# A change to a kernel

A Trainium2 kernel in raw Bass. Each change is traced through the code before it is run; then its result is given, and at the end why.

## The inputs

From the reference program:

~~~python
D_MODEL = 1024
BATCH = 1
SEQ = 128
DEPTH = 2
DEC_BATCH = 1
DEC_SEQ = 256
PAST_LEN = 128
GRID_W = 64
HEAD_DIM = 64
NA_HEADS = 4
NA_WIDTH = NA_HEADS * HEAD_DIM
NA_WIN_ROWS = 8
NA_WIN_COLS = 16
NA_QBLK_COLS = 16
NA_KBLK_COLS = NA_QBLK_COLS + NA_WIN_COLS
SC_WIDTH = 256
DA_HEADS = 4
DA_DIM = 64
DA_QK_WIDTH = 2 * DA_HEADS * DA_DIM
DA_V_WIDTH = DA_HEADS * 2 * DA_DIM
MIX_WIDTH = NA_WIDTH + SC_WIDTH + DA_V_WIDTH
IN_WIDTH = 3 * NA_WIDTH + 3 * SC_WIDTH + 2 * DA_QK_WIDTH + DA_V_WIDTH
IN_SPLITS = (NA_WIDTH, 2 * NA_WIDTH, 3 * NA_WIDTH,
             3 * NA_WIDTH + SC_WIDTH, 3 * NA_WIDTH + 2 * SC_WIDTH, 3 * NA_WIDTH + 3 * SC_WIDTH,
             3 * NA_WIDTH + 3 * SC_WIDTH + DA_QK_WIDTH, 3 * NA_WIDTH + 3 * SC_WIDTH + 2 * DA_QK_WIDTH)
QBLK = 128
ROPE_BASE = 10000.0
N_EXPERTS = 16
N_EXPERT_GROUPS = 4
EXPERTS_PER_GROUP = N_EXPERTS // N_EXPERT_GROUPS
TOP_K = 2
D_EXPERT = 256
DEEPNORM_ALPHA = (2 * DEPTH) ** 0.25
LN_EPS = 1e-5
def setup_inputs(seed: int = 0) -> dict:
    key = jax.random.key(seed)
    def nrm(i, shape, std):
        return jax.random.normal(jax.random.fold_in(key, i), shape, jnp.float32) * std
    D = D_MODEL
    return {
        "x_prompt": nrm(0, (BATCH, SEQ, D), 1.0),
        "x_sample": nrm(1, (DEC_BATCH, DEC_SEQ, D), 1.0),
        "cache_na_k": nrm(2, (DEC_BATCH, DEPTH, PAST_LEN, NA_HEADS, HEAD_DIM), 1.0),
        "cache_na_v": nrm(3, (DEC_BATCH, DEPTH, PAST_LEN, NA_HEADS, HEAD_DIM), 1.0),
        "cache_da_k": nrm(4, (DEC_BATCH, DEPTH, PAST_LEN, 2 * DA_HEADS, DA_DIM), 1.0),
        "cache_da_v": nrm(5, (DEC_BATCH, DEPTH, PAST_LEN, DA_HEADS, 2 * DA_DIM), 1.0),
        "c": nrm(6, (DEC_BATCH, D), 1.0),
        "c_ctx": nrm(7, (D,), 1.0),
        "w_mod": nrm(8, (DEPTH, D, 6 * D), 0.5 * D ** -0.5),
        "b_mod": nrm(9, (DEPTH, 6 * D), 0.02),
        "w_in": nrm(10, (DEPTH, D, IN_WIDTH), D ** -0.5),
        "na_rel_bias": nrm(11, (DEPTH, NA_HEADS, 2 * NA_WIN_ROWS - 1, 2 * NA_WIN_COLS - 1), 0.1),
        "sc_conv_w": nrm(12, (DEPTH, 3, SC_WIDTH), 3 ** -0.5),
        "sc_conv_b": nrm(13, (DEPTH, SC_WIDTH), 0.02),
        "da_lambda": nrm(14, (DEPTH, 4, DA_DIM), 0.1),
        "da_norm_g": 1.0 + nrm(15, (DEPTH, 2 * DA_DIM), 0.02),
        "w_out": nrm(16, (DEPTH, MIX_WIDTH, D), DEEPNORM_BETA * MIX_WIDTH ** -0.5),
        "ln1_g": 1.0 + nrm(17, (DEPTH, D), 0.02),
        "ln1_b": nrm(18, (DEPTH, D), 0.02),
        "w_router": nrm(19, (D, N_EXPERTS), D ** -0.5),
        "b_router": nrm(20, (N_EXPERTS,), 0.01),
        "moe_w1": nrm(21, (DEPTH, N_EXPERTS, D, D_EXPERT), D ** -0.5),
        "moe_w3": nrm(22, (DEPTH, N_EXPERTS, D, D_EXPERT), D ** -0.5),
        "moe_w2": nrm(23, (DEPTH, N_EXPERTS, D_EXPERT, D), DEEPNORM_BETA * D_EXPERT ** -0.5),
        "ln2_g": 1.0 + nrm(24, (DEPTH, D), 0.02),
        "ln2_b": nrm(25, (DEPTH, D), 0.02),
    }
def setup_inputs(seed=0):
    import zlib
    import numpy as np
    out = dict(_drawn_inputs(seed))
    spreads = {}
    factors = {'cache_na_k': 7.546,
     'cache_na_v': 6.631,
     'na_rel_bias': 64.0,
     'sc_conv_b': 30.94,
     'da_lambda': 4.216,
     'da_norm_g': 28.77,
     'b_router': 2.704}
    for name, (base, spread) in spreads.items():
        noise = np.random.default_rng([zlib.crc32(name.encode()), seed]).standard_normal(out[name].shape)
        drawn = base * np.exp(spread * noise) if base else spread * noise
        out[name] = __import__('jax').numpy.asarray(drawn.astype(out[name].dtype))
    for name, factor in factors.items():
        out[name] = (out[name] * factor).astype(out[name].dtype)
    return out
~~~

## The kernel

This version passes the check below. Parts that the changes do not touch are left out, as marked.

~~~python
from contextlib import ExitStack
import numpy as np
import concourse.bass as bass
from concourse import mybir
ALU = mybir.AluOpType
ACT = mybir.ActivationFunctionType
AX = mybir.AxisListType
F32 = mybir.dt.float32
BF16 = mybir.dt.bfloat16
U32 = mybir.dt.uint32
P = 128
D = 1024
KC = D // P
DEPTH = 2
TILES = 3
# ... lines 16 to 19 left out
NA_HEADS = 4
DH = 64
E = 16
GROUPS = 4
DE = 256
HALF = 64
PAIRS = E // 2
BLOCKS = (2 * T // HALF + E - 1 + T // HALF) // 2
EXPERT = 6144
UP = 4096
BUFS = 4
# ... lines 31 to 38 left out
T_FIRST, T_ACTIVE, T_COUNT, T_START, T_LAST, T_NONE, T_BLOCKS, T_WHO = 0, 1, 2, 3, 11, 12, 13, 21
STAGES = PAIRS + 1
# ... lines 41 to 47 left out
V_COL = {"dav": 0, "nav": 512}
# ... lines 49 to 52 left out
SLOT_BANK = {"A": 0, "B": 2, "C": 4, "D": 6, "E": 7}
STEPS = [("da", h, t) for h in range(DA_HEADS) for t in range(TILES)] + \
        [("na", h, t) for h in range(NA_HEADS) for t in range(TILES)]
# ... lines 56 to 63 stand in the diff
            jobs.append((("proj", proj), "BCA"[proj % 3]))
            proj += 1
            if piece in ("dak", "daq"):
                if proj >= 2:
# ... lines 68 to 74 stand in the diff
        if i + 2 < N_STEPS:
            jobs.append((("score", i + 2), "ABC"[(i + 2) % 3]))
# ... lines 77 to 91 left out
    turn, plan = {s: 0 for s in SLOT_BANK}, {}
    for name, slot in jobs:
        assert name not in plan, name
        plan[name] = (slot, turn[slot])
        turn[slot] += 1
    return plan, turn
def hybrid_step_kernel(nc, walls, experts_in, x_in, cond_in, cache_in, bias_in, conv_in, lam_in, lamc_in, gain_in,
                       ln_in, router_in, brouter_in, bmod_in, bmod1_in, const_in,
                       y_prompt, y_sample, new_na_k, new_na_v, new_da_k, new_da_v):
    plan, turns = psum_plan()
# ... lines 102 to 104 left out
    with ExitStack() as ctx:
        def sb(name, shape, dt=F32):
            return ctx.enter_context(nc.sbuf_tensor(name, shape, dt))
        def sem(name):
            return ctx.enter_context(nc.semaphore(name))
        big = sb("big", [P, RING * ITEM + 2 * TILES * D + 4608])
        ring = big[:, 0:RING * ITEM].rearrange("p (s n) -> p s n", s=RING)
        expert_w = big[:, 0:BUFS * EXPERT]
# ... lines 113 to 119 left out
        cache = sb("cache", [P, 1536])
        bias = attn[:, 0:1536].rearrange("p (h s c) -> p h s c", h=NA_HEADS, s=6)
# ... lines 122 to 125 left out
        ln_b = sb("ln_b", [P, 2, D])
        wide = sb("wide", [P, 1280])
        mrow = sb("mrow", [P, 4, 256])
        bmod1 = sb("bmod1", [P, DEPTH, 2, KC])
        modT = sb("modT", [P, 2, 2, KC])
# ... lines 131 to 133 left out
        lamv = sb("lamv", [P, 4, 64])
        lamc = sb("lamc", [P, 2])
        lams = sb("lams", [P, 8])
# ... lines 137 to 142 left out
        kout = cache[:, 0:768]
# ... lines 144 to 149 left out
        mxs = sb("mxs", [P, 3, 2])
# ... lines 151 to 159 stand in the diff
        sel = v_sb[:, :, :].rearrange("p a b -> p (a b)").bitcast(BF16)[:, 0:2 * TILES * P]\
# ... lines 161 to 167 left out
        tabu = sb("tabu", [P, 37], U32)
        gates = sb("gates", [P, 2, TILES])
# ... lines 170 to 176 left out
        xn = act_a
        h2 = shared[:, 0:3072].rearrange("p (t d) -> p t d", t=TILES)
        mix = tail[:, 0:TILES * D].rearrange("p (c t) -> p c t", c=8)
        hT = act_b.rearrange("p (k t) -> p k t", k=KC)
        kT = shared[:, 0:3072].rearrange("p (c t) -> p c t", c=6)
# ... lines 182 to 188 left out
        fetched = [shared[:, 1024 * i:1024 * i + 1024] for i in range(6)]
        arrived = [sem(f"arrived{s}") for s in range(RING)]
        ring_free = sem("ring_free")
        full = {s: sem(f"full_{s}") for s in SLOT_BANK}
        free = {s: sem(f"free_{s}") for s in SLOT_BANK}
        dve_done, act_done, pool_done = sem("dve_done"), sem("act_done"), sem("pool_done")
        cond_in_s, const_in_s, x_in_s, layer_in_s = sem("cond_in"), sem("const_in"), sem("x_in"), sem("layer_in")
        bmod_in_s = sem("bmod_in")
        ln_in_s = sem("ln_in")
        cond_exp, cond_ready = sem("cond_exp"), sem("cond_ready")
# ... lines 199 to 209 stand in the diff
        max_ready, prob_ready, av_done = sem("max_ready"), sem("prob_ready"), sem("av_done")
        ms_ready, rms_ready, on_ready, mix_sc = sem("ms_ready"), sem("rms_ready"), sem("on_ready"), sem("mix_sc")
# ... lines 212 to 218 stand in the diff
        xT_full, xT_ready, up_full, up_exp, hid_ready, hidT_full, hidT_ready, down_full, yo_ready, yo_stored = (
            sem(n) for n in ("xT_full", "xT_ready", "up_full", "up_exp", "hid_ready", "hidT_full", "hidT_ready",
                             "down_full", "yo_ready", "yo_stored"))
        filled = sem("filled")
        silu_step = sem("silu_step")
        pick_in = [sem(f"pick_in{i}") for i in range(6)]
        x_out = sem("x_out")
        def bank(name, n=1):
            b = SLOT_BANK[plan[name][0]]
            return psum[:, b:b + n, :] if n > 1 else psum[:, b, :]
        def claim(eng, L, name):
            slot, turn = plan[name]
            eng.wait_ge(free[slot], L * turns[slot] + turn + 1)
        def produced(ins, name):
            ins.then_inc(full[plan[name][0]], 1)
        def await_product(eng, L, name):
            slot, turn = plan[name]
            eng.wait_ge(full[slot], L * turns[slot] + turn + 1)
        def read_out(ins, name):
            ins.then_inc(free[plan[name][0]], 1)
# ... lines 239 to 241 left out
        def before_last(L):
            return L.with_bounds(min_val=0, max_val=DEPTH - 2)
# ... lines 244 to 248 left out
            def link(ins):
                at[0] += 1
                ins.then_inc(done, 1)
                eng.wait_ge(done, at[0])
# ... lines 253 to 257 left out
        passed = {e: sem(f"passed_{e}") for e in ("sp", "pe", "act", "pool")}
        def stop_here(eng, name):
            eng.sem_inc(passed[name], 1)
        block = ctx.enter_context(nc.Block())
        @block.sync
        def _(sp):
            for s in range(RING):
                sp.dma_start(ring[:, s, :], walls[s]).then_inc(arrived[s], 16)
            with sp.Fori(0, DEPTH) as L:
# ... lines 267 to 278 left out
                with sp.If(L < DEPTH - 1):
                    fill(before_last(L), NEXT0 // RING)
                sp.wait_ge(table_ready, L + 1)
# ... lines 282 to 304 stand in the diff
                pe.wait_ge(arrived[j % RING], (L * (ITEMS // RING) + (j // RING + 2)) * 16)
                return ring[:, j % RING, :]
            def transposes(name, n, src):
                out = bank(name, 2).rearrange("p a b -> p (a b)") if n > 4 else bank(name)
                for k in range(n):
                    ins = pe.transpose(out[:, k * P:(k + 1) * P], src(k), ident)
                produced(ins, name)
# ... lines 312 to 415 left out
            def router_T(L, t):
                pe.wait_ge(h2_ready, 3 * L + t + 1)
                claim(pe, L, ("h2T", t))
                transposes(("h2T", t), KC, lambda k: h2[:, t, :].rearrange("p (a k) -> p a k", k=KC)[:, :, k])
# ... lines 420 to 433 left out
            def up(L, i, w):
                pe.wait_ge(xT_ready, i + L + 1)
                pe.wait_ge(hid_ready, i)
                for k in range(KC):
                    for h in range(2):
                        ins = pe.matmul(psD[HALF * h:HALF * h + HALF, :],
                                        xT[:, k * P + HALF * h:k * P + HALF * h + HALF],
                                        w[h][:, 2 * DE * k:2 * DE * k + 2 * DE],
                                        start=(k == 0), stop=(k == KC - 1), skip_group_check=True)
                ins.then_inc(up_full, 1)
# ... lines 444 to 459 left out
            def buffers(odd):
                return [expert_w[:, q * EXPERT:(q + 1) * EXPERT] for q in (2 * odd, 2 * odd + 1)]
            def stage(L, two, odd):
                w, last_w = buffers(odd), buffers(1 - odd)
                load = lambda at, low, high: pe.value_load(tabu[0:1, bass.ds(two * 2 + (at + odd), 1)], min_val=low, max_val=high)
# ... lines 465 to 488 stand in the diff
                pe.sem_inc(s, 1)
            pe.wait_ge(cond_ready, 2)
            first_mods(first_item)
            pe.wait_ge(const_in_s, 80)
# ... lines 493 to 503 stand in the diff
                    await_read(pe, L, ("hT", t))
                proj = 0
                for n, (piece, half_n) in enumerate(PIECES):
                    w = item(L, W_IN0 + n).rearrange("p (k n) -> p k n", k=KC)
                    jobs = TILES if piece in V_COL else 2
                    for j in range(jobs):
# ... lines 510 to 524 left out
                        if piece in ("dak", "daq"):
                            if proj >= 2:
# ... lines 527 to 532 stand in the diff
                transposes("kout", 6, lambda c: kT[:, c, 0:P])
# ... lines 534 to 552 left out
                with pe.If(L < DEPTH - 1):
                    claim(pe, L, ("logit", 0))
                    first_mods(lambda j: item(L, NEXT0 + j))
                router_T(L, 0)
                with pe.If(L < DEPTH - 1):
                    claim(pe, L, ("logit", 1))
                    first_mods_T(L + 1)
                router(L, 0)
                router_T(L, 1)
                with pe.If(L < DEPTH - 1):
                    pe.wait_ge(mod1_ready, L + 2)
                    stop_here(pe, "pe")
                router(L, 1)
                router_T(L, 2)
                router(L, 2)
                pe.wait_ge(mask_ready, L + 1)
                claim(pe, L, "place")
                place = bank("place")
# ... lines 571 to 587 left out
                first = pe.value_load(tabu[0:1, T_FIRST:T_FIRST + 1], min_val=1, max_val=BLOCKS * DEPTH + 1)
                tokens_T(L, first)
                with pe.Fori(0, PAIRS // 2) as two:
                    for odd in range(2):
                        stage(L, two, odd)
# ... lines 593 to 598 stand in the diff
        @block.scalar
# ... lines 600 to 607 stand in the diff
            for t in range(TILES):
                act.dma_start(x[:, t, :], x_in[t]).then_inc(x_in_s, 16)
# ... lines 610 to 615 left out
            act.activation(conds[:, 0, :, :], condv[:, :, :], ACT.Exp, scale=-1.0).then_inc(cond_exp, 1)
            for s in (xT_ready, up_exp, hidT_ready):
                act.sem_inc(s, 1)
# ... lines 619 to 635 stand in the diff
                        name = ("proj", proj)
                        await_product(act, L, name)
# ... lines 638 to 642 left out
                        else:
                            ins = act.activation(qT[:, QCH[piece] + 2 * half_n + j, :], bank(name)[:, 0:T], copy,
# ... lines 645 to 650 stand in the diff
                act.dma_start(new_da_k[L], kout[:, 0:512]).then_inc(state_out, 16)
                act.dma_start(new_na_k[L], kout[:, 512:768]).then_inc(state_out, 16)
                act.dma_start(new_da_v[L], v_sb[:, 0, 0:512]).then_inc(state_out, 16)
                act.dma_start(new_na_v[L], v_sb[:, 0, 512:768]).then_inc(state_out, 16)
# ... lines 655 to 708 left out
                def h2T_out(t):
                    name = ("h2T", t)
                    await_product(act, L, name)
                    read_out(act.activation(hT[:, :, t * P:(t + 1) * P],
                                            bank(name, 2).rearrange("p a (b q) -> p (a b) q", q=P), copy), name)
                    act.wait_ge(h2_ready, 3 * L + t + 1)
                    act.dma_start(h2_d[t * P:(t + 1) * P, :], h2[:, t, :]).then_inc(h2_stored, 16)
                def logit_exps(t):
                    name = ("logit", t)
                    await_product(act, L, name)
                    read_out(act.activation(rt[:, 0, t * E:(t + 1) * E], bank(name)[:, 0:E], ACT.Exp, scale=-1.0), name)
                def post_norm(t):
                    normalise(L, 3 + 2 * t, x[:, t, :], x[:, t, :])
                def pre_norm(t):
                    normalise(L, 4 + 2 * t, x[:, t, :], h2[:, t, :])
                post_norm(0)
                pre_norm(0)
                post_norm(1)
                pre_norm(1)
                h2T_out(0)
                post_norm(2)
                logit_exps(0)
                h2T_out(1)
                pre_norm(2)
                logit_exps(1)
                h2T_out(2)
                logit_exps(2)
                act.wait_ge(table_ready, L + 1)
                stop_here(act, "act")
                first = act.value_load(tabu[0:1, T_FIRST:T_FIRST + 1], min_val=1, max_val=BLOCKS * DEPTH + 1)
# ... lines 739 to 761 left out
                with act.If(count > 1):
                    with act.Fori(1, count) as j:
                        up_exps(first + j)
                        tokens_out(first + j + 1)
# ... lines 766 to 773 stand in the diff
            act.wait_ge(x_out, 48)
            act.wait_ge(state_out, 64 * DEPTH + 16)
        @block.vector
        def _(dve):
            restart, link = chain(dve, dve_done)
            tt, ts, stt = dve.tensor_tensor, dve.tensor_scalar, dve.scalar_tensor_tensor
            def norm_stats(L, n, src):
                for half_n in range(2):
# ... lines 782 to 787 stand in the diff
                    dve.wait_ge(bmod_in_s, 64 * (L + 1))
                await_product(dve, L, name)
                link(tt(mrow[:, v - 2, :], bank(name)[:, 0:256], mrow[:, v - 2, :], ALU.add))
                dve.sem_inc(free[plan[name][0]], 1)
# ... lines 792 to 802 left out
            link(ts(conds[:, 1, :, :], conds[:, 0, :, :], 1.0, None, ALU.add))
# ... lines 804 to 809 stand in the diff
            dve.tensor_copy(constb[:, 2 * P:3 * P], wide[:, P:2 * P]).then_inc(constb_ready, 1)
# ... lines 811 to 815 left out
            def first_mods_out(layer, b):
# ... lines 817 to 823 left out
                dve.wait_ge(mod1_biased, layer + 1)
# ... lines 825 to 849 stand in the diff
                    src = (kT[:, c, :] if c < 4 else qT[:, c - 4, :])[:, P:P + LAT]
# ... lines 851 to 929 left out
                def gain_bias(t):
                    link(tt(x[:, t, :], x[:, t, :], ln_b[:, 0, :], ALU.mult))
                    link(tt(x[:, t, :], x[:, t, :], ln_b[:, 1, :], ALU.add))
                    dve.sem_inc(gained, 1)
                def first_residual(t):
                    name = ("y", t)
                    await_product(dve, L, name)
                    ins = tt(wide[:, 0:D], bank(name, 2).rearrange("p a b -> p (a b)"), gate_b[:, min(t, 1), :], ALU.mult)
                    read_out(ins, name)
                    await_read(dve, L, name)
# ... lines 940 to 950 stand in the diff
                first_residual(0)
                first_gain(0)
                dve.wait_ge(mod2_in, 16 * (L + 1))
                modulate(0)
                first_residual(1)
                first_gain(1)
                with dve.If(L < DEPTH - 1):
                    first_mods_rows(L + 1)
                first_residual(2)
                modulate(1)
                with dve.If(L < DEPTH - 1):
                    first_mods_out(L + 1, bmod1[:, bass.ds(before_last(L) + 1, 1), :, :].rearrange("p u v k -> p (u v) k"))
                first_gain(2)
                modulate(2)
                def v16(n):
                    return rt[:, n, :]
                def v44(n):
# ... lines 968 to 1046 left out
                t16 = lambda n: rt[:, n, :].rearrange("p (t e) -> p t e", t=TILES)
# ... lines 1048 to 1052 left out
                for a, who in ((0, 14), (1, 13)):
                    link(tt(v16(3), v16(0), v16(who), ALU.mult))
# ... lines 1055 to 1062 stand in the diff
                link(dve.tensor_reduce(st[:, 14:20], over, AX.X, ALU.add))
                link(stt(st[:, 8:14], st[:, 14:20], float(HALF), st[:, 8:14], ALU.mult, ALU.add))
# ... lines 1065 to 1077 left out
                for part in range(2):
                    for t in range(TILES):
                        ins = ts(where[:, t::TILES, part, :], blk[:, t::TILES, :],
# ... lines 1081 to 1086 stand in the diff
                read_out(tt(gidx[:, :], src[:, 0:COLS], pair[:, 0, 0:COLS], ALU.add), "index")
                first = dve.value_load(tabu[0:1, T_FIRST:T_FIRST + 1], min_val=1, max_val=BLOCKS * DEPTH + 1)
                count = dve.value_load(tabu[0:1, T_COUNT:T_COUNT + 1], min_val=1, max_val=BLOCKS)
                with dve.Fori(0, count) as j:
# ... lines 1091 to 1098 left out
                    dve.wait_ge(hidT_full, i)
# ... lines 1100 to 1133 stand in the diff
                pool.dma_start(lamv[:, :, :], lam_in[l].partition_broadcast(P)).then_inc(layer_in_s, 16)
                pool.dma_start(lamc[:, :], lamc_in[l].partition_broadcast(P)).then_inc(layer_in_s, 16)
                pool.dma_start(gain[:, :], gain_in[l].partition_broadcast(P)).then_inc(layer_in_s, 16)
                pool.dma_start(bias[:, :, :, :], bias_in[l]).then_inc(layer_in_s, 16)
# ... lines 1138 to 1153 stand in the diff
                                   .broadcast_to([P, 6 * NA_HEADS, GRID_W]), ALU.add).then_inc(bias_ready, 1)
                with pool.If(L < 1):
                    pool.wait_ge(ln_in_s, 16)
# ... lines 1157 to 1180 left out
                first = pool.value_load(tabu[0:1, T_FIRST:T_FIRST + 1], min_val=1, max_val=BLOCKS * DEPTH + 1)
                count = pool.value_load(tabu[0:1, T_COUNT:T_COUNT + 1], min_val=1, max_val=BLOCKS)
                with pool.Fori(0, count + 1) as j:
# ... lines 1184 to 1186 left out
                    pool.wait_ge(gcol_ready, i + 1)
                    stop_here(pool, "pool")
                    pool.indirect_dma_start(xg, None, h2_d[:, :],
                                            bass.IndirectOffsetOnAxis(gcol[:, 0:1], 0)).then_inc(xg_in, 16)
                pool.wait_ge(xT_ready, first + count + L + 1)
                pool.wait_ge(yo_stored, (first + count) * 16 + 16)
                stop_here(pool, "pool")
                for t in range(TILES):
                    for a in range(2):
                        pool.indirect_dma_start(fetched[2 * t + a], None, moe_d[:, :],
                                                bass.IndirectOffsetOnAxis(ridx[:, a, t:t + 1], 0))\
                            .then_inc(pick_in[2 * t + a], 16)
                with pool.If(L < DEPTH - 1):
                    pool.wait_ge(state_out, 64 * (L + 1) + 16)
# ... lines 1201 to 1208 stand in the diff
    c[:, C_ID:C_ID + P] = np.eye(P)
# ... lines 1210 to 1236 left out
    up = np.concatenate([w1.reshape(DEPTH, E, P, KC, DE), w3.reshape(DEPTH, E, P, KC, DE)], axis=4)
# ... lines 1238 to 1270 left out
    cache = np.concatenate([a(cache_da_k)[0].reshape(DEPTH, P, 512), a(cache_na_k)[0].reshape(DEPTH, P, 256),
                            a(cache_da_v)[0].reshape(DEPTH, P, 512), a(cache_na_v)[0].reshape(DEPTH, P, 256)], axis=2)
    conv = np.concatenate([a(sc_conv_w), a(sc_conv_b)[:, None]], axis=1).reshape(DEPTH, 4, 2, P).transpose(0, 3, 2, 1)
    lam_init = [0.8 - 0.6 * math.exp(-0.3 * l) for l in range(DEPTH)]
    ins = {
        "weights": _weights(a(w_mod), a(w_in), a(w_out)),
        "experts": _experts(a(moe_w1), a(moe_w3), a(moe_w2)),
        "x": np.concatenate([a(x_prompt)[0], a(x_sample)[0]]).reshape(TILES, P, D),
        "cond": np.stack([a(c_ctx), a(c)[0]]).reshape(2, P, KC).transpose(1, 0, 2),
        "cache": cache,
# ... lines 1281 to 1292 left out
    ins = {k: np.ascontiguousarray(v) for k, v in ins.items()}
# ... lines 1294 to 1303 left out
~~~

## The check

Each version is built for the chip and then run in the instruction-level simulator with its race detector on. The run must end, and the outputs must be finite and agree with the reference within bounds. A version can fail by a data race, a semaphore race, a deadlock, NaN or inf, wrong values, a read of memory that it has not written, or a refusal by the build. The simulator fills memory that was never written with NaN and refuses most reads of bytes that still belong to an earlier tile. The race detector takes semaphore waits and drains, with what follows from them, as order. Queue order serves between TensorE's matmuls and transposes, except in the row-tile case below; on another engine it does not order a compute instruction's write after an earlier compute instruction's read, whatever the distance. It also counts as data races, when nothing orders them, two engines on one PSUM bank and 32-partition quadrant, reads included; two matmuls from different row tiles of one tiling mode into one bank and quadrant; and two Pool instructions in which different Q7 cores both read or both write the same 16 partitions, the cores being counted from each operand's start partition. A wait on an engine's compute instruction covers its earlier compute instructions. Most reads of SBUF or PSUM bytes last written under another tensor's name are refused, padding included.

## Change 1, to the kernel above

~~~diff
--- before.py
+++ after.py
@@ -56,8 +56,7 @@
 N_STEPS = len(STEPS)
 MIX_DELAY = 4
 def psum_plan():
-    jobs = [("cacheT", "A")]
-    jobs += [(("hT", t), "BCA"[t]) for t in range(TILES)]
+    jobs = [(("hT", t), "BCA"[t]) for t in range(TILES)]
     proj = 0
     for piece, half in PIECES:
         for j in range(TILES if piece in V_COL else 2):
@@ -68,7 +67,7 @@
                     jobs.append((("rope", proj - 2), "DE"[proj % 2]))
             elif proj == 9:
                 jobs.append((("rope", 7), "DE"[1]))
-    jobs.append(("kout", "B"))
+    jobs += [("cacheT", "C"), ("kout", "B")]
     jobs += [(("score", 0), "A"), (("score", 1), "B")]
     mixes = 0
     for i, (kind, h, t) in enumerate(STEPS):
@@ -151,9 +150,9 @@
         rsum = sb("rsum", [P, 3, 2])
         rinv = sb("rinv", [P, 3, 4])
         msr = sb("msr", [P, 4, TILES])
-        stats = sb("stats", [P, 3, 2, 6])
-        mv = sb("mv", [P, 3, 2])
-        lnv = sb("lnv", [P, 3, 4])
+        stats = sb("stats", [P, 6, 2, 6])
+        mv = sb("mv", [P, 6, 2])
+        lnv = sb("lnv", [P, 6, 3])
         half = sb("half", [P, 4])
         rt = sb("rt", [P, 16, TILES * E])
         pair = wide[:, 0:1024].rearrange("p (b n) -> p b n", b=2)
@@ -199,11 +198,13 @@
         constb_ready = sem("constb_ready")
         lam_dot, lam_exp = sem("lam_dot"), sem("lam_exp")
         stats_ready, rstd_ready, xn_ready = sem("stats_ready"), sem("rstd_ready"), sem("xn_ready")
+        pre_mv, pre_rstd, pre_xn = sem("pre_mv"), sem("pre_rstd"), sem("pre_xn")
         gained = sem("gained")
         mrow_ready, mod_stored = sem("mrow_ready"), sem("mod_stored")
         mod1_full, mod1_rows, mod1T_full, mod1_biased, mod1_ready = (
             sem(n) for n in ("mod1_full", "mod1_rows", "mod1T_full", "mod1_biased", "mod1_ready"))
         gate1_in, mod2_in, gate2_in = sem("gate1_in"), sem("mod2_in"), sem("gate2_in")
+        hT_second = sem("hT_second")
         roped = sem("roped")
         kout_ready, state_out = sem("kout_ready"), sem("state_out")
         bias_ready = sem("bias_ready")
@@ -212,7 +213,9 @@
         h2_ready, h2_stored = sem("h2_ready"), sem("h2_stored")
         mask_ready, sel_ready, sidx_ready = sem("mask_ready"), sem("sel_ready"), sem("sidx_ready")
         table_ready = sem("table_ready")
+        gates_ready, first_gated = sem("gates_ready"), sem("first_gated")
         pair_done = sem("pair_done")
+        up_used = sem("up_used")
         up_in = [sem(f"up_in{q}") for q in range(BUFS)]
         down_in = [sem(f"down_in{q}") for q in range(BUFS)]
         xg_in, gcol_ready = sem("xg_in"), sem("gcol_ready")
@@ -282,23 +285,30 @@
                 stop_here(sp, "sp")
                 active = sp.value_load(tabu[0:1, T_ACTIVE:T_ACTIVE + 1], min_val=1, max_val=E)
                 first = sp.value_load(tabu[0:1, T_FIRST:T_FIRST + 1], min_val=1, max_val=BLOCKS * DEPTH + 1)
-                for r in range(E):
-                    q = r % BUFS
-                    if r == 2:
-                        sp.wait_ge(xg_in, (first + L) * 16)
-                        stop_here(sp, "sp")
-                    if r >= BUFS:
-                        sp.wait_ge(pair_done, L * STAGES + ((r - BUFS) // 2 + 3))
-                        stop_here(sp, "sp")
-                    with sp.If(active > r - r % 2):
-                        who = sp.value_load(tabu[0:1, T_WHO + r:T_WHO + r + 1], min_val=0, max_val=E - 1)
-                        sp.dma_start(expert_w[:, q * EXPERT:q * EXPERT + UP], experts_in[L * E + who, :, 0:UP])\
-                            .then_inc(up_in[q], 16)
-                        sp.dma_start(expert_w[:, q * EXPERT + UP:(q + 1) * EXPERT], experts_in[L * E + who, :, UP:EXPERT])\
-                            .then_inc(down_in[q], 16)
+                for m in range(PAIRS):
+                    buffers = [(2 * m + h) % BUFS for h in range(2)]
+                    if m > 1:
+                        sp.wait_ge(up_used, L * PAIRS + (m - 1))
+                    stop_here(sp, "sp")
+                    with sp.If(active > 2 * m):
+                        who = [sp.value_load(tabu[0:1, T_WHO + 2 * m + h:T_WHO + 2 * m + h + 1], min_val=0, max_val=E - 1)
+                               for h in range(2)]
+                        for h, q in enumerate(buffers):
+                            sp.dma_start(expert_w[:, q * EXPERT:q * EXPERT + UP], experts_in[L * E + who[h], :, 0:UP])\
+                                .then_inc(up_in[q], 16)
+                        if m == 0:
+                            sp.wait_ge(xg_in, (first + L) * 16)
+                        if m > 1:
+                            sp.wait_ge(pair_done, L * STAGES + (m + 1))
+                        for h, q in enumerate(buffers):
+                            sp.dma_start(expert_w[:, q * EXPERT + UP:(q + 1) * EXPERT], experts_in[L * E + who[h], :, UP:EXPERT])\
+                                .then_inc(down_in[q], 16)
                     with sp.Else():
-                        sp.sem_inc(up_in[q], 16)
-                        sp.sem_inc(down_in[q], 16)
+                        if m > 1:
+                            sp.wait_ge(pair_done, L * STAGES + (m + 1))
+                        for q in buffers:
+                            sp.sem_inc(up_in[q], 16)
+                            sp.sem_inc(down_in[q], 16)
         @block.tensor
         def _(pe):
             def item(L, j):
@@ -465,24 +475,30 @@
                 start = load(T_START, 1, BLOCKS * DEPTH + 1)
                 blocks = load(T_BLOCKS, 0, T // HALF)
                 before = load(T_BLOCKS - 1, 0, T // HALF)
+                for h in range(2):
+                    pe.wait_ge(up_in[2 * odd + h], (L * (E // BUFS) + two + 1) * 16)
+                with pe.If(blocks > 0):
+                    up(L, start, w)
                 with pe.If(before > 0):
+                    for h in range(2):
+                        pe.wait_ge(down_in[2 * (1 - odd) + h], (L * (E // BUFS) + two + odd) * 16)
                     for n in range(2):
                         down(start, last_w, n)
                 pe.drain().then_inc(pair_done, 1)
-                for weights_in in (up_in, down_in):
-                    for h in range(2):
-                        pe.wait_ge(weights_in[2 * odd + h], (L * (E // BUFS) + two + 1) * 16)
                 with pe.If(blocks > 0):
-                    up(L, start, w)
                     tokens_T(L, start + 1)
                     hidden_T(start)
                     with pe.If(blocks > 1):
+                        for h in range(2):
+                            pe.wait_ge(down_in[2 * odd + h], (L * (E // BUFS) + two + 1) * 16)
+                        stop_here(pe, "pe")
                         with pe.Fori(1, blocks) as j:
                             up(L, start + j, w)
                             down(start + j, w, 0)
                             tokens_T(L, start + j + 1)
                             down(start + j, w, 1)
                             hidden_T(start + j)
+                pe.drain().then_inc(up_used, 1)
             for s in SLOT_BANK:
                 pe.sem_inc(free[s], 1)
             for s in (pair_done, xT_full, up_full, hidT_full, down_full):
@@ -493,11 +509,8 @@
             first_mods_T(0)
             pe.wait_ge(constb_ready, 4)
             with pe.Fori(0, DEPTH) as L:
-                pe.wait_ge(layer_in_s, (L + 1) * 16 * 6)
-                claim(pe, L, "cacheT")
-                transposes("cacheT", 6, lambda c: cache[:, c * P:(c + 1) * P])
                 for t in range(TILES):
-                    pe.wait_ge(xn_ready, 12 * L + t + 1)
+                    pe.wait_ge(pre_xn, 3 * L + t + 1)
                     claim(pe, L, ("hT", t))
                     transposes(("hT", t), KC, lambda k: xn[:, t, :].rearrange("p (a k) -> p a k", k=KC)[:, :, k])
                 for t in range(TILES):
@@ -527,6 +540,9 @@
                                 rope(L, proj - 2)
                         elif proj == 9:
                             rope(L, 7)
+                pe.wait_ge(layer_in_s, (L + 1) * 16 * 6)
+                claim(pe, L, "cacheT")
+                transposes("cacheT", 6, lambda c: cache[:, c * P:(c + 1) * P])
                 for n in (9, 10, 11):
                     await_read(pe, L, ("proj", n))
                 claim(pe, L, "kout")
@@ -593,6 +609,8 @@
                 end = pe.value_load(tabu[0:1, T_LAST:T_LAST + 1], min_val=2, max_val=BLOCKS * DEPTH + 1)
                 before = pe.value_load(tabu[0:1, T_BLOCKS + PAIRS - 1:T_BLOCKS + PAIRS], min_val=0, max_val=T // HALF)
                 with pe.If(before > 0):
+                    for h in range(2):
+                        pe.wait_ge(down_in[2 + h], (L + 1) * (E // BUFS) * 16)
                     for n in range(2):
                         down(end, buffers(1), n)
                 pe.drain().then_inc(pair_done, 1)
@@ -600,8 +618,12 @@
         def _(act):
             restart, link = chain(act, act_done)
             copy = ACT.Copy
+            def pre_normalise(layer, t):
+                act.wait_ge(pre_rstd, 3 * layer + t + 1)
+                act.activation(xn[:, t, :], x[:, t, :], ACT.Identity, scale=lnv[:, 3 + t, 1:2],
+                               bias=lnv[:, 3 + t, 2:3]).then_inc(pre_xn, 1)
             def normalise(L, n, src, dst):
-                act.wait_ge(rstd_ready, 12 * L + n + 1)
+                act.wait_ge(rstd_ready, 9 * L + n - 2)
                 act.activation(dst, src, ACT.Identity, scale=lnv[:, n % 3, 1:2],
                                bias=lnv[:, n % 3, 2:3]).then_inc(xn_ready, 1)
             act.dma_start(condv[:, :, :], cond_in).then_inc(cond_in_s, 16)
@@ -619,17 +641,20 @@
             act.sem_inc(yo_ready, 2)
             act.sem_inc(yo_stored, 32)
             act.sem_inc(state_out, 16)
+            for t in range(TILES):
+                pre_normalise(0, t)
             with act.Fori(0, DEPTH) as L:
                 restart()
+                act.wait_ge(mod1_ready, L + 1)
                 for t in range(TILES):
-                    normalise(L, t, x[:, t, :], xn[:, t, :])
-                    if t == 0:
-                        await_product(act, L, "cacheT")
-                        read_out(act.activation(kT[:, :, 384:512],
-                                                bank("cacheT", 2).rearrange("p a b -> p (a b)")[:, 0:768]
-                                                .rearrange("p (c t) -> p c t", c=6), copy), "cacheT")
-                act.wait_ge(lam_dot, 2 * L + 2)
-                act.activation(lams[:, 2:4], lams[:, 0:2], ACT.Exp).then_inc(lam_exp, 1)
+                    name = ("hT", t)
+                    await_product(act, L, name)
+                    c = min(t, 1)
+                    for k in range(KC // 2, KC):
+                        ins = act.activation(hT[:, k, t * P:(t + 1) * P],
+                                             bank(name, 2).rearrange("p a b -> p (a b)")[:, k * P:(k + 1) * P],
+                                             ACT.Identity, scale=modT[:, c, 1, k:k + 1], bias=modT[:, c, 0, k:k + 1])
+                    ins.then_inc(hT_second, 1)
                 proj = 0
                 for piece, half_n in PIECES:
                     for j in range(TILES if piece in V_COL else 2):
@@ -645,6 +670,11 @@
                                                  scale=SCALE if piece in ("daq", "naq") else 1.0)
                         read_out(ins, name)
                         proj += 1
+                act.wait_ge(lam_dot, 2 * L + 2)
+                act.activation(lams[:, 2:4], lams[:, 0:2], ACT.Exp).then_inc(lam_exp, 1)
+                await_product(act, L, "cacheT")
+                read_out(act.activation(kT[:, :, 384:512], bank("cacheT", 2).rearrange("p a b -> p (a b)")[:, 0:768]
+                                        .rearrange("p (c t) -> p c t", c=6), copy), "cacheT")
                 await_product(act, L, "kout")
                 read_out(act.activation(kout[:, :], bank("kout", 2).rearrange("p a b -> p (a b)")[:, 0:768], copy), "kout")
                 await_read(act, L, "kout")
@@ -766,8 +796,16 @@
                         block_out(first + j, j - 1)
                         hidden_out(first + j)
                 block_out(first + count, count - 1)
+                act.wait_ge(gates_ready, L + 1)
                 for t in range(TILES):
-                    normalise(L, 9 + t, x[:, t, :], x[:, t, :])
+                    act.wait_ge(pick_in[2 * t], 16 * (L + 1))
+                    act.activation(fetched[2 * t], fetched[2 * t], copy, scale=gates[:, 0, t:t + 1]).then_inc(first_gated, 1)
+                normalise(L, 9, x[:, 0, :], x[:, 0, :])
+                normalise(L, 10, x[:, 1, :], x[:, 1, :])
+                normalise(L, 11, x[:, 2, :], x[:, 2, :])
+                with act.If(L < DEPTH - 1):
+                    for t in range(TILES):
+                        pre_normalise(L + 1, t)
             for t in range(TILES):
                 act.wait_ge(gained, 6 * (DEPTH - 1) + 3 + t + 2)
                 act.dma_start(y_prompt if t == 0 else y_sample[(t - 1) * P:t * P, :], x[:, t, :]).then_inc(x_out, 16)
@@ -782,6 +820,11 @@
                     ins = dve.bn_stats(stats[:, n % 3, half_n, :], src[:, 512 * half_n:512 * half_n + 512])
                     link(ins)
                 dve.bn_aggr(mv[:, n % 3, :], stats[:, n % 3, :, :].rearrange("p a b -> p (a b)")).then_inc(stats_ready, 1)
+            def pre_stats(t):
+                for half_n in range(2):
+                    ins = dve.bn_stats(stats[:, 3 + t, half_n, :], x[:, t, 512 * half_n:512 * half_n + 512])
+                    link(ins)
+                dve.bn_aggr(mv[:, 3 + t, :], stats[:, 3 + t, :, :].rearrange("p a b -> p (a b)")).then_inc(pre_mv, 1)
             def mod_out(L, v):
                 name = ("mod", v)
                 if v == 2:
@@ -804,6 +847,9 @@
             link(dve.reciprocal(conds[:, 0, :, :], conds[:, 1, :, :]))
             tt(condT[:, :, 0:2], condv[:, :, :].rearrange("p c k -> p k c"),
                conds[:, 0, :, :].rearrange("p c k -> p k c"), ALU.mult).then_inc(cond_ready, 1)
+            dve.wait_ge(x_in_s, 48)
+            for t in range(TILES):
+                pre_stats(t)
             dve.wait_ge(const_in_s, 80)
             dve.tensor_copy(constb[:, 0:P], wide[:, 0:P]).then_inc(constb_ready, 1)
             dve.memset(constb[:, P:2 * P], 1.0).then_inc(constb_ready, 1)
@@ -825,25 +871,23 @@
                 ts(modT[:, :, 1, :], modT[:, :, 1, :], 1.0, None, ALU.add).then_inc(mod1_ready, 1)
             first_mods_rows(0)
             first_mods_out(0, bmod1[:, 0, :, :])
-            dve.wait_ge(x_in_s, 48)
             with dve.Fori(0, DEPTH) as L:
                 restart()
-                for t in range(TILES):
-                    dve.wait_ge(gained, 6 * L + 1) if t == 0 else None
-                    norm_stats(L, t, x[:, t, :])
-                dve.wait_ge(layer_in_s, (L + 1) * 16 * 6)
-                link(tt(wide[:, 0:128].rearrange("p (a b) -> p a b", a=2), lamv[:, 0:3:2, :], lamv[:, 1:4:2, :], ALU.mult))
-                for a in range(2):
-                    dve.tensor_reduce(lams[:, a:a + 1], wide[:, 64 * a:64 * a + 64], AX.X, ALU.add).then_inc(lam_dot, 1)
                 dve.wait_ge(mod1_ready, L + 1)
                 for t in range(TILES):
                     name = ("hT", t)
                     await_product(dve, L, name)
                     c = min(t, 1)
-                    for k in range(KC):
+                    for k in range(KC // 2):
                         ins = ts(hT[:, k, t * P:(t + 1) * P], bank(name, 2).rearrange("p a b -> p (a b)")[:, k * P:(k + 1) * P],
                                  modT[:, c, 1, k:k + 1], modT[:, c, 0, k:k + 1], ALU.mult, ALU.add)
+                    dve.wait_ge(hT_second, 3 * L + t + 1)
                     read_out(ins, name)
+                dve.wait_ge(layer_in_s, (L + 1) * 16 * 6)
+                link(tt(wide[:, 0:128].rearrange("p (a b) -> p a b", a=2), lamv[:, 0:3:2, :], lamv[:, 1:4:2, :], ALU.mult))
+                for a in range(2):
+                    dve.tensor_reduce(lams[:, a:a + 1], wide[:, 64 * a:64 * a + 64], AX.X, ALU.add).then_inc(lam_dot, 1)
+                dve.wait_ge(lam_dot, 2 * L + 2)
                 for c in range(8):
                     name = ("rope", c)
                     await_product(dve, L, name)
@@ -940,11 +984,11 @@
                     residual(t, wide[:, 0:D])
                     norm_stats(L, 3 + 2 * t, x[:, t, :])
                 def first_gain(t):
-                    dve.wait_ge(xn_ready, 12 * L + 4 + 2 * t)
+                    dve.wait_ge(xn_ready, 9 * L + 1 + 2 * t)
                     gain_bias(t)
                     norm_stats(L, 4 + 2 * t, x[:, t, :])
                 def modulate(t):
-                    dve.wait_ge(xn_ready, 12 * L + 5 + 2 * t)
+                    dve.wait_ge(xn_ready, 9 * L + 2 + 2 * t)
                     link(stt(h2[:, t, :], mod2_b[:, min(t, 1), 1, :], 1.0, h2[:, t, :], ALU.add, ALU.mult))
                     tt(h2[:, t, :], h2[:, t, :], mod2_b[:, min(t, 1), 0, :], ALU.add).then_inc(h2_ready, 1)
                 dve.wait_ge(ln_in_s, (2 * L + 1) * 16)
@@ -1055,8 +1099,6 @@
                     link(dve.tensor_reduce(st[:, 8 + 3 * a:11 + 3 * a], t16(3), AX.X, ALU.add))
                     link(tt(v16(3), v16(10), v16(who), ALU.mult))
                     link(dve.tensor_reduce(st[:, 14 + 3 * a:17 + 3 * a], t16(3), AX.X, ALU.add))
-                    link(tt(v16(3), v16(9), v16(who), ALU.mult))
-                    link(dve.tensor_reduce(gates[:, a, :], t16(3), AX.X, ALU.add))
                 over = pair[:, 0, 0:30].rearrange("p (c j) -> p c j", c=6)
                 link(tt(over, cols(st[:, 14:20], 5),
                         const[:, C_HALF + 1:C_HALF + 6].rearrange("p (u j) -> p u j", u=1).broadcast_to([P, 6, 5]), ALU.is_ge))
@@ -1081,6 +1123,10 @@
                                  const[:, C_TOK + 2 * t + part:C_TOK + 2 * t + part + 1], None, ALU.mult)
                 link(ins)
                 dve.sem_inc(sel_ready, 1)
+                for a, who in ((0, 14), (1, 13)):
+                    link(tt(v16(3), v16(9), v16(who), ALU.mult))
+                    link(dve.tensor_reduce(gates[:, a, :], t16(3), AX.X, ALU.add))
+                dve.sem_inc(gates_ready, 1)
                 await_product(dve, L, "index")
                 src = bank("index")[:, 0:2 * COLS]
                 link(dve.tensor_copy(pair[:, 0, 0:COLS], src[:, COLS:2 * COLS]))
@@ -1100,34 +1146,37 @@
                     tt(hid, silu, psD[:, DE:2 * DE], ALU.mult).then_inc(hid_ready, 1)
                 def combine(t):
                     a, b = fetched[2 * t], fetched[2 * t + 1]
-                    dve.wait_ge(pick_in[2 * t], 16 * (L + 1))
+                    dve.wait_ge(first_gated, 3 * L + t + 1)
                     dve.wait_ge(pick_in[2 * t + 1], 16 * (L + 1))
-                    link(ts(a, a, gates[:, 0, t:t + 1], None, ALU.mult))
                     link(stt(a, b, gates[:, 1, t:t + 1], a, ALU.mult, ALU.add))
                     link(tt(a, a, gate_b[:, min(t, 1), :], ALU.mult))
                     residual(t, a)
                     norm_stats(L, 9 + t, x[:, t, :])
-                def second_gain(t):
-                    dve.wait_ge(xn_ready, 12 * L + 10 + t)
-                    gain_bias(t)
                 dve.wait_ge(gate2_in, 16 * (L + 1))
                 dve.wait_ge(ln_in_s, (2 * L + 2) * 16)
                 combine(0)
                 combine(1)
-                second_gain(0)
                 combine(2)
-                second_gain(1)
-                second_gain(2)
+                for t in range(2):
+                    dve.wait_ge(gained, 6 * L + 5 + t)
+                    pre_stats(t)
+                dve.wait_ge(xn_ready, 9 * L + 9)
+                gain_bias(2)
+                pre_stats(2)
         @block.gpsimd
         def _(pool):
             restart, link = chain(pool, pool_done)
             def rstd(L, n):
-                pool.wait_ge(stats_ready, 12 * L + n + 1)
-                b = n % 3
+                pool.wait_ge(stats_ready, 9 * L + n - 2)
+                reciprocal_root(n % 3, rstd_ready)
+            def pre_rstd_of(layer, t):
+                pool.wait_ge(pre_mv, 3 * layer + t + 1)
+                reciprocal_root(3 + t, pre_rstd)
+            def reciprocal_root(b, done):
                 link(pool.tensor_tensor(lnv[:, b, 0:1], mv[:, b, 1:2], half[:, 3:4], ALU.add))
                 link(pool.tensor_tensor(lnv[:, b, 1:2], lnv[:, b, 0:1], half[:, 0:1], ALU.pow))
                 pool.tensor_scalar(lnv[:, b, 2:3], mv[:, b, 0:1], lnv[:, b, 1:2], -1.0, ALU.mult, ALU.mult)\
-                    .then_inc(rstd_ready, 1)
+                    .then_inc(done, 1)
             def layer_loads(l):
                 pool.dma_start(cache[:, :], cache_in[l]).then_inc(layer_in_s, 16)
                 pool.dma_start(convp[:, :, :], conv_in[l]).then_inc(layer_in_s, 16)
@@ -1138,16 +1187,16 @@
                 for g in range(4):
                     pool.dma_start(mrow[32 * g:32 * g + 32, :, :], bmod_in[l, g].partition_broadcast(32)).then_inc(bmod_in_s, 16)
             pool.wait_ge(cond_ready, 1)
+            for t in range(TILES):
+                pre_rstd_of(0, t)
+            layer_loads(0)
             pool.wait_ge(const_in_s, 80)
-            layer_loads(0)
             pool.sem_inc(gcol_ready, 1)
             with pool.Fori(0, DEPTH) as L:
                 restart()
                 pool.wait_ge(gained, 6 * L + 1)
                 stop_here(pool, "pool")
                 pool.dma_start(ln_b[:, :, :], ln_in[L, 0:2].partition_broadcast(P)).then_inc(ln_in_s, 16)
-                for t in range(TILES):
-                    rstd(L, t)
                 pool.wait_ge(layer_in_s, (L + 1) * 16 * 6)
                 flat = bias[:, :, :, :].rearrange("p h s c -> p (h s) c")
                 pool.tensor_tensor(flat, flat, const[:, C_MASK:C_MASK + GRID_W].rearrange("p (u c) -> p u c", u=1)
@@ -1201,8 +1250,15 @@
                     pool.wait_ge(pair_done, (L + 1) * STAGES + 1)
                     stop_here(pool, "pool")
                     layer_loads(before_last(L) + 1)
+                pool.wait_ge(ln_in_s, (2 * L + 2) * 16)
+                for t in range(2):
+                    rstd(L, 9 + t)
+                    pool.wait_ge(xn_ready, 9 * L + 7 + t)
+                    link(pool.tensor_tensor(x[:, t, :], x[:, t, :], ln_b[:, 0, :], ALU.mult))
+                    pool.tensor_tensor(x[:, t, :], x[:, t, :], ln_b[:, 1, :], ALU.add).then_inc(gained, 1)
+                rstd(L, 11)
                 for t in range(TILES):
-                    rstd(L, 9 + t)
+                    pre_rstd_of(L + 1, t)
 def _constants():
     c = np.zeros((P, N_CONST), np.float32)
     p = np.arange(P)
~~~

### Trace

1. Diff hunks in order.
 - `psum_plan`: "cacheT" moves from slot A, first, to slot C after the projections.
 - `stats`, `mv`, `lnv` grow to six slots; `lnv` goes from 4 columns to 3.
 - New semaphores: `pre_mv`, `pre_rstd`, `pre_xn`, `hT_second`, `gates_ready`, `first_gated`, `up_used`.
 - SP expert loads go pair by pair, up weights first, on `up_in`, `down_in`, `up_used`, `pair_done`.
 - PE `stage`: `up` precedes `down`; a second drain increments `up_used`.
 - PE layer start waits `pre_xn`; cacheT transposes move after the projections.
 - PE tail gains a `down_in` wait.
 - ACT: `pre_normalise`; `normalise` counts 9 per layer; half of each hT evacuation; lam exp and cacheT later; first gate on `fetched`.
 - DVE: `pre_stats`, the first half of hT, later lam products, later `gates`, shorter `combine`.
 - Pool: `pre_rstd_of`, `layer_loads(0)` before the const wait, final gain and bias for tiles 0 and 1.

2. Slots. PE issues hT, projections, cacheT, kout, as the plan does. Slot C gives cacheT banks 4 and 5, and 6×128 = 768 columns fit two banks. ACT reads cacheT after its last projection read and before kout, matching PE order. Closed by `jobs += [("cacheT", "C"), ("kout", "B")]`.

3. Norm counters. `normalise` now runs for n = 3 to 11, nine per layer. n=3 waits `9 * L + n - 2` = 9L+1, and n=11 waits 9L+9. DVE `first_gain(2)` waits 9L+5, which is n=7, and `modulate(2)` waits 9L+6, which is n=8. Pool waits 9L+7 and 9L+8 for n=9 and 10. These agree. `pre_mv` gets 3 before the loop and 3 per layer, 9 in all; Pool's last wait is 3·2+2+1 = 9. `pre_xn` gets 3 before the loop and 3 in layer 0; PE's last wait is 3+2+1 = 6. All are met.

4. `gained`. Pool's `6 * L + 1` wait at L=0 implies one starting increment. The first gains bring it to 6L+4, Pool to 6L+5 and 6L+6, and DVE's `gain_bias(2)` to 6L+7. DVE waits 6L+5 and 6L+6 before its own increment, so the two incrementing engines are ordered. ACT's final waits of 11, 12 and 13 are met. Pool's gain multiplies are separated from the adds by `link`, and all operands lie in SBUF. No fault.

5. Expert stream. For m=2, SP waits `up_used` ≥ 8L+1, the end of stage 0, whose buffers 0 and 1 it refills. Its down load waits `pair_done` ≥ 9L+3; with the starting increment that is stage 1, where pair 0's first block's `down` runs. For m=7: `up_used` 8L+6 is stage 5, and `pair_done` 9L+8 is stage 6. PE at two=0, odd=1 waits `down_in[0]`, `down_in[1]` ≥ (4L+1)·16, the first loads; at two=1, odd=0 it waits buffers 2 and 3 at (4L+1)·16, pair 1. The tail waits (L+1)·4·16. No cycle appears: stage m-1 needs only up loads of pair m-1 and down loads of pair m-2, both issued before SP blocks for pair m's down load.

6. Gating. `gates_ready` rises once a layer after linked reductions. ACT scales `fetched[2 * t]` after its `pick_in`, and DVE waits `first_gated` 3L+t+1, which matches. Whether rows 9, 13 and 14 of `rt` survive to the moved place depends partly on omitted lines 1065 to 1077.

7. Early layer-0 norm. Pool reads `half` after `cond_ready` ≥ 1; its writer is omitted. The bytes of `act_a` are also defined in omitted lines, so whether the early `xn` write overlaps start-up data cannot be settled here.

8. hT evacuation, PSUM side. hT tiles take slots B, C, A: banks 2–3, 4–5, 0–1. DVE reads k = 0..3, columns 0 to 511, the first bank. ACT reads k = 4..7, the second bank. The two reads use different banks, so the bank rule is kept. ACT waits `mod1_ready` before reading `modT`.

9. hT evacuation, release. Does the release of a slot wait for both halves? DVE's lines are:
 `ins = ts(hT[:, k, ...` for k 0..3,
 `dve.wait_ge(hT_second, 3 * L + t + 1)`,
 `read_out(ins, name)`.
 `read_out` does `ins.then_inc(free[...], 1)`. The increment therefore belongs to the k=3 `ts`, issued before the wait. The Trainium skill's PSUM page says engine-attached updates fire on instruction completion. So `free` rises when DVE's half is done; the wait delays only later DVE instructions.

10. By hand, L=0.
 - t=0: DVE's k=3 increments `free[B]`, then DVE waits `hT_second` ≥ 1.
 - t=1: its `ts` follow that wait, so `free[C]` does order ACT's tile 0 half; DVE then waits ≥ 2.
 - t=2: `free[A]` orders ACT's halves of tiles 0 and 1. The wait for ≥ 3 comes after that increment, so ACT's tile 2 half is not covered.

11. What does PE wait for? After the transposes come three `await_read(pe, L, ("hT", t))`, then the projections. That helper's body is omitted, but it takes the same product name, and `hT_second` occurs only in ACT's increment and DVE's wait. The new semaphore gives PE no order after ACT's tile 2 half. Can another chain supply it? `pre_xn` and `mod1_ready` precede ACT's hT work. ACT's first later signal is `read_out` of a projection, which needs that projection to have run. The first three projections use slots B, C and A, whose previous users are the hT tiles, so their slot claims need no projection read from ACT.

12. Collision. A first piece of type V takes three jobs, one per tile, and reaches tile 2 at projection 2. A first piece of the other type yields outputs `bank(name)[:, 0:T]` over all tokens, so it needs tile 2 at projection 0. Either way PE reads `hT[:, 4..7, 256:384]`, while ACT's `ins = act.activation(hT[:, k, t * P:(t + 1) * P], ...` for t=2 writes those bytes with no order between them. In layer 0 the premature read could also touch unwritten `hT`; whether it does depends on timing, while the missing order does not.

13. Weighing. The counters, expert stream and gating traced above balance; steps 6 and 7 leave limited unknowns. The certain fault is tile 2's second half of `hT`: the release sits on an instruction ahead of its protecting wait, leaving an SBUF write by ACT unordered with PE's reads. It is met in the first projections of layer 0. An uninitialised read ranks below it as a possible timing consequence. The forecast is a data race.

Verdict before the run: it fails with a data race (chance of passing: 5 in 100).

### Result

The version failed with a data race.

~~~text
RaceCondition: Single-core race (core 0)
READ(big) without proper synchronization with prior op WRITE(big) which is Activation instruction #22, but this READ is only synchronized with Activation instructions through #21.
Prior Instruction I-2674 : ACT Activation wait:S[full_A]>=R[Activation_tmp_2671] out=[dt.float32@big_set+21248:[[27136, 128], [1, 128]]] in=[dt.float32@psum_set+512:[[4096, 128], [1, 128]], dt.float32@modT_set+20:[[32, 128], [1, 1]], dt.float32@modT_set+28:[[32, 128], [1, 1]], 0] func=ActivationFunctionType.Identity 
Current Instruction I-856 :  PE Matmult out=[dt.float32@psum_set+1024:[[4096, 128], [1, 384]]] in=[dt.float32@big_set+20992:[[27136, 128], [1, 384]], dt.float32@big_set+1024:[[27136, 128], [1, 128]]] start_tensor_calc=False stop_tensor_calc=False tile_size=(128, 128) tile_position=(0, 0) 
~~~

## Trying a fix

Step 9 found this fault. Activation #22, writing `big_set+21248` from bank 1 after `full_A`, is ACT's k=4 for tile 2; I-856 is projection 0 reading that chunk's 384 columns from 20992. The release must follow `hT_second`, so the wait belongs before the releasing `ts`.

~~~diff
--- before.py
+++ after.py
@@ -880,7 +880,8 @@
                     c = min(t, 1)
                     for k in range(KC // 2):
+                        if k == KC // 2 - 1:
+                            dve.wait_ge(hT_second, 3 * L + t + 1)
                         ins = ts(hT[:, k, t * P:(t + 1) * P], bank(name, 2).rearrange("p a b -> p (a b)")[:, k * P:(k + 1) * P],
                                  modT[:, c, 1, k:k + 1], modT[:, c, 0, k:k + 1], ALU.mult, ALU.add)
-                    dve.wait_ge(hT_second, 3 * L + t + 1)
                     read_out(ins, name)
                 dve.wait_ge(layer_in_s, (L + 1) * 16 * 6)
~~~

The k=3 `ts` now starts after ACT's half of its tile, and its completion releases the slot, so PE's read follows both halves. ACT's half needs only `mod1_ready` and the transposes, so no cycle arises, and every count stays. The remaining risk is a second fault that the first one hid: the moved `gates` rows, or the early `xn` write over bytes whose layout is left out. A pass is more likely than not. Chance of passing: 76 in 100.

The patched version passed the check.

The pass confirms that ordering DVE's k=3 `ts` after ACT's half closes the reported race; no other fault showed, and the patched version was not run on a chip. The patch cures the fault and keeps the split of the evacuation. It gives up the overlap of that one `ts` with ACT's half. A wait of PE on `hT_second` before the projections would also order the reads, and PE's later writes to slot A with them; only the increment itself would stay early. That form was not run.

## Why change 1 failed

A release has to come after every access that it stands for, unless the engine that relies on it also waits for the rest. The PSUM skill page ties an attached increment to the completion of its own instruction, so a wait placed behind that instruction cannot hold it back.

Before the change DVE made all eight `ts` of a tile, and the last one carried the release, so its completion covered the whole tile. A chip could be harmed too, since the overview page calls unsynchronised concurrent access a real hazard; that was not tried.

The trace in hindsight. Steps 9 and 10 decided it. Recounting the semaphore values, slots and banks finds them right, but step 5 makes two slips. In the loop `down(start + j, w, 0)` comes before `hidden_T(start + j)`, so it serves the block before. The `down(start, last_w, n)` of stage 1 is therefore that of pair 0's last block, not its first; the count 9L+3 stands.

Step 5 also says that stage m-1 needs only two sets of loads. With `blocks > 1` it waits for its own pair's down loads as well. SP issues those before pair m's up loads, so there is still no cycle.

Step 12 left open whether the first piece is of V type. The message points to the other type, since its matmul takes all 384 tokens as one operand. Steps 6 and 7 rested on left-out lines; the pass shows no fault there under the check. Step 11 inferred what `await_read` waits on from its name, and both runs agree with it. The early release of slot A is gone from the patched version, whose release follows both halves.

To carry over. When a second engine takes over part of the work that a release stands for, check which instruction carries the release and what else the waiting engine waits for. An increment attached to an instruction issued before the wait for the other engine is not delayed by that wait. Here the last tile shows it, because PE waits for all three releases and no later release carries that tile's wait.
